# A change to a kernel

A Trainium2 kernel in raw Bass. Each change is traced through the code before it is run; then its result is given, and at the end why.

## The inputs

From the reference program:

~~~python
D_MODEL = 1024
BATCH = 1
SEQ = 512
DEPTH = 2
SSM_GROUP = 16
N_GROUPS = D_MODEL // SSM_GROUP
SSM_STATE = 64
N_HEADS = 16
HEAD_DIM = D_MODEL // N_HEADS
ATTN_DIM = N_HEADS * HEAD_DIM
D_FF = 4 * D_MODEL
Q_BLOCK = 128
N_A_LAYERS = DEPTH // 2
N_B_LAYERS = DEPTH - N_A_LAYERS
RMS_EPS = 1e-6
DT_MIN = 1e-3
DT_MAX = 1e-1
DEPTH_2 = 1
MEM_LEN = 256
DIFF_HEADS = 8
DIFF_HEAD_DIM = 64
DIFF_V_DIM = 2 * DIFF_HEAD_DIM
DIFF_QK_WIDTH = DIFF_HEADS * 2 * DIFF_HEAD_DIM
DIFF_WIDTH = DIFF_HEADS * DIFF_V_DIM
CONV_WIDTH = D_MODEL
CONV_K = 3
MEM_HEADS = 4
MEM_HEAD_DIM = 256
MEM_WIDTH = MEM_HEADS * MEM_HEAD_DIM
N_BRANCH = 3
D_FF_2 = 4 * D_MODEL
NORM_EPS = 1e-6
MASK_VALUE = -1e30
SPLIT_SIZES = (DIFF_QK_WIDTH, DIFF_QK_WIDTH, DIFF_WIDTH, 3 * CONV_WIDTH, MEM_WIDTH, N_BRANCH * D_MODEL)
SPLIT_POINTS = tuple(int(v) for v in np.cumsum(SPLIT_SIZES)[:-1])
PROJ_WIDTH = int(sum(SPLIT_SIZES))
_drawn_inputs = setup_inputs
def setup_inputs(seed=0):
    out = dict(first_inputs(seed))
    for name, value in second_inputs(seed + 1).items():
        if name != "x":
            out[name + "_2"] = value
    return out
def setup_inputs(seed=0):
    import zlib
    import numpy as np
    out = dict(_drawn_inputs(seed))
    spreads = {}
    factors = {'ssm_a_re': 64.0,
     'norm_mem_g_2': 8.0,
     'q_norm_g_2': 6.577,
     'k_norm_g_2': 6.163,
     'lam_k1_2': 2.997,
     'lam_q2_2': 24.141,
     'lam_k2_2': 64.0,
     'subln_g_2': 11.855,
     'mq_norm_g_2': 8.0,
     'mk_norm_g_2': 8.0,
     'norm_mlp_g_2': 3.802}
    for name, (base, spread) in spreads.items():
        noise = np.random.default_rng([zlib.crc32(name.encode()), seed]).standard_normal(out[name].shape)
        drawn = base * np.exp(spread * noise) if base else spread * noise
        out[name] = __import__('jax').numpy.asarray(drawn.astype(out[name].dtype))
    for name, factor in factors.items():
        out[name] = (out[name] * factor).astype(out[name].dtype)
    return out
~~~

## The kernel

This version passes the check below. Parts that the changes do not touch are left out, as marked.

~~~python
import math
from contextlib import ExitStack
import numpy as np
import concourse.bass as bass
from concourse import mybir
F32 = mybir.dt.float32
F32R = mybir.dt.float32r
BF16 = mybir.dt.bfloat16
ACT = mybir.ActivationFunctionType
ALU = mybir.AluOpType
AX = mybir.AxisListType
P = 128
D = 1024
L = 512
KC = D // P
# ... lines 16 to 18 left out
EPS = 1e-6
# ... lines 20 to 30 left out
HEADS = 16
HD = 64
DH = 8
# ... lines 34 to 45 left out
FIRST, COUNT, NSLAB = {}, dict(STAGES), 0
for _n, _c in STAGES:
    FIRST[_n] = NSLAB
    NSLAB += _c
RAW = 4
# ... lines 51 to 56 left out
class Slab:
    def __init__(self, at, idx, it, body):
        self.at, self.idx, self.it, self.body = at, idx, it, body
    def done(self, d=0):
        n = self.at + d + 1
        return n if self.it is None else self.it * self.body + n
    def raw_full(self, d=0):
        n = 16 * ((self.at + d) // RAW + 1)
        return n if self.it is None else self.it * (16 * self.body // RAW) + n
    def chunk(self, per=1):
        n = self.idx // per
        return n if self.it is None else self.it * (self.body // per) + n
# ... lines 69 to 73 left out
        self.n, self.it, self.per = {}, None, {}
    def up(self, sem, by=1):
        self.n[sem] = self.n.get(sem, 0) + by
        return self.now(sem)
    def now(self, sem, d=0):
# ... lines 79 to 81 left out
    before = {s: cnt.n.get(s, 0) for s in per}
    with eng.Fori(0, times) as it:
        cnt.it, cnt.per = it, per
        yield it
        cnt.it, cnt.per = None, {}
# ... lines 87 to 89 left out
def slabs(eng, cnt, name, per, body=4, peel=0):
    first, count = FIRST[name], COUNT[name]
    if first + count == NSLAB:
        peel = count // body
    for s in range(min(peel * body, count)):
        yield Slab(first + s, s, None, 0)
    turns = count // body - peel
    if count % body or turns < 2:
        for s in range(peel * body, count):
            yield Slab(first + s, s, None, 0)
        return
    for it in loop(eng, cnt, turns, per):
        for s in range(body):
            yield Slab(first + peel * body + s, peel * body + s, it, body)
def two_blocks(nc, a):
    ctx = ExitStack()
    base = 16512
    KB = 1024
    def at(name, off, shape, dt=F32):
        return nc.alloc_sbuf_tensor_at(name, [P] + list(shape), dt, offset=base + off)
    R = at("resid", 0, [KC, L])
    raw = at("w_raw", 16 * KB, [RAW, D])
    WH = at("w_hi", 32 * KB, [2, D], F32R)
    WL = at("w_lo", 40 * KB, [2, D], F32R)
# ... lines 114 to 117 left out
    XH, XL = at("x_hi", P1 * KB, [KC, L], F32R), at("x_lo", (P1 + 16) * KB, [KC, L], F32R)
    AH, AL = at("a_hi", P2 * KB, [KC, L], F32R), at("a_lo", (P2 + 16) * KB, [KC, L], F32R)
# ... lines 120 to 132 left out
    FZ, FS, FT, ONES16 = (at(n, (P3 + 24 + 2 * i) * KB, [L]) for i, n in enumerate(("f_z", "f_s", "f_t", "f_one")))
# ... lines 134 to 151 left out
    S = ss("ssm_s", G * NK * 4, [G, NK])
# ... lines 153 to 187 left out
    RB = sm("rms", [L])
    T, T2, SQ, ACC, PSQ = (sm(n, [L]) for n in ("t", "t2", "sq", "acc", "psq"))
# ... lines 190 to 221 left out
    with ctx:
        LIN = [pb("lin0"), pb("lin1")]
# ... lines 224 to 227 left out
        TRP = ctx.enter_context(nc.psum_tensor("tr", [P, 2 * 512], F32))
        TR = [TRP[:, 0:512], TRP[:, 512:1024], pb("tr2")]
        AUX = TR[2]
# ... lines 231 to 242 left out
        def slot(sl):
# ... lines 244 to 247 left out
            return WH[:, b, :], WL[:, b, :], LIN[b]
        def sem(name):
            return ctx.enter_context(nc.semaphore(name))
        s_raw = [sem(f"raw_full{i}") for i in range(RAW)]
        s_hi, s_lo = sem("w_hi_done"), sem("w_lo_done")
        s_used, s_evac = sem("slab_used"), sem("slab_evac")
        s_x, s_hid = sem("x_ready"), sem("hid_ready")
        s_t, s_h = sem("t_ready"), sem("h_ready")
        s_step, s_astep, s_pstep = sem("dve_step"), sem("act_step"), sem("pool_step")
        s_in = [sem(f"in{i}") for i in range(7)]
        s_out = sem("out_written")
        s_ss, s_ms, s_v, s_rt = sem("sumsq_ready"), sem("meansq_ready"), sem("var_ready"), sem("root_ready")
        s_sig, s_sq, s_tp = sem("sig_ready"), sem("square_ready"), sem("transposed")
        s_const = sem("consts_ready")
        s_sqh = sem("square_hi")
        s_pad, s_rows, s_frow = sem("fox_padded"), sem("f_rows"), [sem(f"f_ready{par}") for par in range(2)]
        s_qk, s_vt = sem("fox_qk_ready"), sem("fox_v_ready")
        s_dup, s_fold, s_sum = sem("fox_copies"), sem("fox_folded"), sem("fox_summed")
        s_sc, s_mx, s_e, s_p = sem("scores_done"), sem("max_ready"), sem("exp_ready"), sem("probs_ready")
        s_ph, s_pl, s_o, s_oh = sem("probs_hi"), sem("probs_lo"), sem("attn_out"), sem("attn_hi")
        s_tab, s_b0, s_cl, s_wt, s_wtt, s_wi = (sem(n) for n in ("tables_ready", "b0_ready", "cl_ready", "wt_ready", "wt_transposed", "wi_ready"))
        s_k, s_kp, s_vk, s_vr, s_yk = (sem(n) for n in ("kernels_done", "kp_ready", "inflow_done", "inflow_read", "within_done"))
        s_mt = [sem(f"mt_full{i}") for i in range(2)]
        s_u, s_usq, s_usum = (sem(n) for n in ("u_ready", "u_squares", "u_sum"))
        s_pow, s_xt, s_kd = (sem(n) for n in ("powers_ready", "power_tables", "kp_d_added"))
        s_state, s_y2, s_z = (sem(n) for n in ("states_ready", "y2_done", "z_ready"))
        s_zd, s_zb = ([sem(f"{n}{i}") for i in range(ZP)] for n in ("z_dram", "zb_full"))
        s_mg = sem("merged_ready")
        s_memin = sem("mem_in")
        s_cols, s_me, s_mex = sem("cols_in"), sem("mem_early_in"), sem("mem_scaled")
        s_mw = [sem(f"mem_w{i}") for i in range(RAW)]
        s_mu, s_mread, s_mst, s_kvr = sem("mem_slab_used"), sem("mem_pair_read"), sem("mem_stored"), sem("mem_kv_raw_in")
        s_keym, s_keyr, s_krt, s_kt, s_ksq, s_km, s_kroot, s_kn, s_khi, s_vhi, s_mkv = (sem(n) for n in (
            "key_means", "key_root", "key_rms_ready", "mem_k_scaled", "mem_k_squared", "mem_k_means", "mem_k_root",
            "mem_k_normed", "mem_k_hi", "mem_v_hi", "mem_kv_ready"))
        s_xq, s_xsum, s_xcomb = sem("x_squared"), sem("x_sums_ready"), sem("x_sums_combined")
        s_gfm, s_rnorm = sem("final_mix_ready"), sem("resid_normed")
# ... lines 285 to 294 left out
        def _(sp):
            def load(slot, slab, full):
                sp.dma_start(raw[:, slot, :], a["w"][bass.ds(slab, 1), :, :].rearrange("a p n -> (a p) n")).then_inc(full, 16)
# ... lines 298 to 306 left out
            def mem_load(i):
                if i >= RAW:
                    sp.wait_ge(s_mu, i - RAW + 1)
                sp.dma_start(raw[:, i % RAW, :], a["w_mem"][i]).then_inc(s_mw[i % RAW], 16)
# ... lines 311 to 335 left out
            def z_load(h):
                sp.wait_ge(s_zd[h], 16 * CH)
                sp.dma_start(ZB[:, h * KC // ZP:(h + 1) * KC // ZP, :],
                             a["z"][h * D // ZP:(h + 1) * D // ZP].rearrange("(n p) t -> p n t", p=P)).then_inc(s_zb[h], 16)
# ... lines 340 to 350 left out
            def loads(first, last):
                with sp.Fori(first // RAW, last // RAW) as it:
                    for s in range(RAW):
                        sp.wait_ge(s_lo, it * RAW + (s + 1 - RAW))
# ... lines 355 to 367 left out
            for n in range(first, last):
                sp.wait_ge(s_lo, n - RAW + 1)
                load(n % RAW, n, s_raw[n % RAW])
                pair, j = divmod(n - qkv0 - 6, 3)
# ... lines 372 to 374 left out
            for n in range(NSLAB // RAW * RAW, NSLAB):
                sp.wait_ge(s_lo, n - RAW + 1)
# ... lines 377 to 382 left out
        def _(pe):
            c = Counts()
            def linear(sl, xh, xl, cols=L, mid=None, ready=None, mid_at=3):
                wh, wl, bank = slot(sl)
                pe.wait_ge(s_lo, sl.done())
                if sl.at >= 2 and bank in LIN:
                    pe.wait_ge(s_evac, sl.done(-2))
                out = bank[:, 0:cols]
                for k in range(KC):
                    if ready is not None:
                        pe.wait_ge(s_x, ready(k))
                    if isinstance(mid, dict):
                        if k in mid:
                            mid[k]()
                    elif k == mid_at and mid is not None:
                        mid()
                    w = slice(k * P, (k + 1) * P)
                    nc.tensor.matmul(out, wh[:, w], xh[:, k, 0:cols], start=(k == 0), stop=False)
                    nc.tensor.matmul(out, wh[:, w], xl[:, k, 0:cols], start=False, stop=False)
                    last = nc.tensor.matmul(out, wl[:, w], xh[:, k, 0:cols], start=False, stop=(k == KC - 1))
                last.then_inc(s_used, 1)
# ... lines 404 to 406 left out
            def chunks(n=KC, per=1):
                x0 = c.now(s_x)
                c.up(s_x, n)
                return lambda k: x0 + per * (k + 1)
            def stage(name, xh, xl, cols=L, ready=None, norm=False, mid=None, mid_at=3):
                first = ready is not None
                second = None
                for sl in slabs(pe, c, name, {}, peel=int(first)):
                    if second is not None:
                        linear(sl, xh, xl, cols, second, None, 2)
                    else:
                        linear(sl, xh, xl, cols, mid if first else None, ready if first else None, mid_at)
                    second = mean_square if first and norm else None
                    first = False
            mem_at = [0]
            def memory(n):
                for i in range(mem_at[0], mem_at[0] + n):
                    slab, k = divmod(i, KC)
                    pair, half = divmod(slab, 2)
# ... lines 426 to 486 left out
            def within(b):
                pe.wait_ge(s_mt[b % 2], 16 * CH * (b // 2 + 1))
                if WB[b] in MB_OF:
                    pe.wait_ge(s_mread, max(p for p in range(MEM_PAIRS - 1) if MB_OF[p] is WB[b]) + 1)
# ... lines 491 to 495 left out
            def outflow(b):
                for part in range(1, len(PARTS)):
                    if b * GB == PARTS[part - 1]:
                        pe.wait_ge(s_state, part)
# ... lines 500 to 526 left out
            def glu_part(sl, chunks_of):
                pe.wait_ge(s_lo, sl.done())
# ... lines 529 to 534 left out
                if chunks_of[-1] == KC - 1:
                    last.then_inc(s_used, 1)
# ... lines 537 to 544 left out
            def mlp(name):
# ... lines 546 to 548 left out
                for part in ("up0", "up1", "down0", "up2", "down1", "up3", "down2", "down3"):
# ... lines 550 to 553 left out
                    else:
                        pe.wait_ge(s_hid, hid0 + KC * (q + 1))
# ... lines 556 to 558 left out
            def to_keys(name, xh, xl, cols=L, blocks=TB, first=None, behind=None):
                def turn(t, x_seen):
                    pe.wait_ge(s_x, x_seen)
                    for b in range(blocks):
                        last = nc.tensor.transpose(TR[0][:, b * P:(b + 1) * P], t[:, b * P:(b + 1) * P], ident[:])
                    last.then_inc(s_tp, 1)
                before = None
                for sl in slabs(pe, c, name, {s_x: 4}, peel=1):
                    def mid():
                        pe.wait_ge(s_evac, sl.done(-1))
                        turn((T, T2)[(sl.idx + 1) % 2], c.now(s_x, -1))
                    linear(sl, xh, xl, cols, mid if before else first)
                    if behind is not None and before is None:
                        behind()
                    before = sl
                    c.up(s_x)
                def last_turn():
# ... lines 576 to 582 stand in the diff
                for qb in (q for bank in BANKS for q in bank):
                    n = (qb + 1) * P
                    out = CS[qb]
                    q = slice(qb * P, (qb + 1) * P)
                    nc.tensor.matmul(out, FQA[:, par, q], FKA[:, par, 0:n], start=True, stop=False)
                    last = nc.tensor.matmul(out, FQB[:, par, q], FKB[:, par, 0:n], start=False, stop=True)
# ... lines 589 to 610 left out
            def fox_scores(h):
                pair, par = h // 2, h % 2
                pe.wait_ge(s_frow[par], 16 * 4 * (pair + 1))
                pe.wait_ge(s_qk, 4 * pair + 3 + par)
                pe.wait_ge(s_dup, 4 * pair + 3 + par)
                causal_scores(par)
# ... lines 617 to 639 left out
            def fox_o_part(sl, chunks_of):
                if chunks_of[0] == 0:
                    pe.wait_ge(s_lo, sl.done())
                    if sl.idx < 2:
# ... lines 644 to 648 left out
                    nc.tensor.matmul(bank[:], wh[:, w], QH[:, k, :], start=(k == 0), stop=False)
                    nc.tensor.matmul(bank[:], wh[:, w], QL[:, k, :], start=False, stop=False)
                    last = nc.tensor.matmul(bank[:], wl[:, w], QH[:, k, :], start=False, stop=(k == KC - 1))
                if chunks_of[-1] == KC - 1:
                    last.then_inc(s_used, 1)
# ... lines 654 to 660 stand in the diff
            for pair in range(HEADS // 2):
# ... lines 662 to 668 stand in the diff
                fox_scores(2 * pair + 1)
                pe.wait_ge(s_sum, 2 * pair)
                pe.wait_ge(s_vt, pair + 1)
                causal_transposes(F_E[0])
                if more:
                    linear(nxt[1], AH, AL, mid=lambda: probs_out(pair, 0), mid_at=5)
                else:
                    fox_o_part(early[1], range(5))
                    probs_out(pair, 0)
                    fox_o_part(early[1], range(5, KC - 1))
                pe.wait_ge(s_sum, 2 * pair + 1)
# ... lines 680 to 689 left out
                if more:
                    fox_scores(2 * pair + 2)
                    pe.wait_ge(s_evac, nxt[2].done())
# ... lines 693 to 700 left out
            def final_mean_squares():
                pe.wait_ge(s_xcomb, 1)
                nc.tensor.matmul(AUX[:], onesd, SQ[:], start=True, stop=True).then_inc(s_ms, 1)
                nc.tensor.matmul(TR[1][:], onesd, ACC[:], start=True, stop=True).then_inc(s_ms, 1)
            def qk_sums(out, hi, lo):
                pe.wait_ge(s_sqh, c.up(s_sqh, 2))
# ... lines 707 to 709 left out
            def square_sums(out, ones, hi, start=True, stop=True):
                pe.wait_ge(s_sqh, c.up(s_sqh, 2))
# ... lines 712 to 747 left out
                pe.wait_ge(s_e, c.up(s_e, TB))
                dif_scores(0, 1)
            tail = query_keys(chunks(), first_scores)
            c.up(s_x, 2 * KC)
            tail = to_keys("dif_v", XH, XL, first=tail, behind=second_scores)
# ... lines 753 to 759 stand in the diff
                causal_transposes(D_E[0])
                pe.wait_ge(s_e, c.up(s_e, TB))
                if h + 1 < DH:
                    dif_scores(h + 1, 0)
                linear(Slab(FIRST["conv"] + 3 * h + 2, 3 * h + 2, None, 0), XH, XL)
                pe.wait_ge(s_pl, c.up(s_pl, 3))
                causal_values(TR[0], VH2, VL2, D_PH, D_PL, slice(h * P, (h + 1) * P))
                if h + 1 < DH:
                    pe.wait_ge(s_e, c.up(s_e, TB))
                    dif_scores(h + 1, 1)
            c.up(s_x, 2 * DH)
            def last_head():
                pe.wait_ge(s_x, c.now(s_x))
# ... lines 773 to 779 stand in the diff
                    else:
                        linear(sl, xh, xl)
            mixed("dif_o", QH, QL)
            mean_square(ML)
            for mb in range(MB):
                last = nc.tensor.matmul(TR[1][:, mb * HD:(mb + 1) * HD], ACC[:, mb * P:(mb + 1) * P], onesd[:, 0:HD],
                                        start=(mb == 0), stop=(mb == MB - 1))
            last.then_inc(s_keym, 1)
            def key_means():
                pe.wait_ge(s_ksq, c.up(s_ksq))
                for j in range(2):
                    last = nc.tensor.matmul(AUX[:, 0:ML], onesd, KSQ[:, j * ML:(j + 1) * ML], start=(j == 0), stop=(j == 1))
# ... lines 792 to 818 left out
            tail = mem_queries(first_mem_scores)
# ... lines 820 to 847 left out
        def _(act):
            c = Counts()
            def split_hi(sl):
# ... lines 851 to 853 left out
                if sl.at >= 0:
                    act.wait_ge(s_used, sl.done())
                nc.scalar.activation(WH[:, b, :], raw[:, r, :], ACT.Copy).then_inc(s_hi, 1)
            def early_hi(n):
                act.wait_ge(s_raw[n % RAW], 16 * (n // RAW + 1))
                nc.scalar.activation(WH34[:, EARLY[n], :], raw[:, n % RAW, :], ACT.Copy).then_inc(s_hi, 1)
            def f32(ap):
                return ap.bitcast(F32)
            def hi(dst, src, scale=1.0):
                nc.scalar.activation(dst, src, ACT.Copy, scale=scale).then_inc(s_h, 1)
            def root(y, ms, per=D, ready=s_ms):
                act.wait_ge(ready, c.up(ready))
                i = PERS.index(per) if per else len(PERS)
                nc.scalar.activation(y, ms, ACT.Abs_reciprocal_sqrt, bias=epsc[:, i:i + 1]).then_inc(s_rt, 1)
                c.up(s_rt)
            def root_and_half_square(y, ms, t, per):
                root(y, ms, per)
                act.wait_ge(s_rt, c.now(s_rt))
                nc.scalar.activation(t, y, ACT.Square, scale=0.5 ** 0.5).then_inc(s_rt, 1)
                c.up(s_rt)
            act.dma_start(T2[:, 0:5 * G], a["ssm_s"]).then_inc(s_in[0], 16)
# ... lines 875 to 887 left out
            def mem_read(p):
# ... lines 889 to 893 left out
                nc.scalar.activation(mem_stage[p], MB_OF[p][:], ACT.Copy).then_inc(s_mread, 1)
            top, bot = slice(0, NS), slice(NS, P)
            act.wait_ge(s_pow, 1)
            for first, x, y in ((0, XT, YT), (1, XTP, YTP)):
                if first:
                    act.wait_ge(s_in[2], 16)
                    act.wait_ge(s_me, 16)
                    for k in range(KC):
                        nc.scalar.activation(ME[:, k, :], ME[:, k, :], ACT.Copy, scale=vec["memg"][:, k:k + 1]).then_inc(s_mex, 1)
# ... lines 903 to 1012 left out
            hd = slice(0, HEADS)
# ... lines 1014 to 1039 left out
            def causal_hi(dst):
                act.wait_ge(s_tp, c.up(s_tp))
                for bank, n in ((0, L), (1, L), (2, 2 * P)):
                    nc.scalar.activation(dst[:, bank * L:bank * L + n], TR[bank][:, 0:n], ACT.Copy).then_inc(s_ph, 1)
            FOLD = (SQ, PSQ)
            def fox_fold(par):
                act.wait_ge(s_o, c.up(s_o))
                nc.scalar.activation(FOLD[par][0:HD, :], TR[0][HD:P, :], ACT.Copy).then_inc(s_fold, 1)
            def fox_out(par, ch):
                act.wait_ge(s_sum, 2 * ch + par + 1)
                nc.scalar.activation(QH[HALF[par], ch, :], ACC[HALF[par], :], ACT.Copy).then_inc(s_oh, 1)
# ... lines 1051 to 1093 left out
            nc.scalar.activation(lam2[:], lam2[:], ACT.Exp).then_inc(s_rt, 1)
# ... lines 1095 to 1101 left out
            def squares(src, i=0):
                nc.scalar.activation((SQH, SQH2)[i][:], src[:], ACT.Square).then_inc(s_sqh, 1)
                nc.scalar.activation((SQ, SQ2)[i][:], src[:], ACT.Square).then_inc(s_sqh, 1)
# ... lines 1105 to 1109 left out
            def qk_hi(i):
                act.wait_ge(s_t, c.up(s_t))
# ... lines 1112 to 1133 left out
            def mem_queries(before_last):
                def group_his(g):
                    for i in range(2 * g, 2 * g + 2):
                        act.wait_ge(s_t, c.up(s_t))
# ... lines 1138 to 1150 left out
                root_and_half_square(ACC[:], AUX[:], T2[:], 2 * P)
                group_his(KC // 2 - 1)
            def dif_out(n):
                act.wait_ge(s_t, c.up(s_t))
                hi(QH[:, n, :], T[:])
            for h in range(DH):
                conv = [Slab(FIRST["conv"] + 3 * h + i, 3 * h + i, None, 0) for i in range(3)]
# ... lines 1158 to 1176 stand in the diff
                if i == 0:
                    act.wait_ge(s_evac, FIRST["conv"] + COUNT["conv"])
                    act.wait_ge(s_o, c.now(s_o))
                    act.wait_ge(s_mst, 16 * MEM_PAIRS)
                    act.dma_start(MX[:], a["mem"]).then_inc(s_memin, 16)
# ... lines 1182 to 1187 left out
            def mixed(name, b):
                for sl in slabs(act, c, name, {s_mg: 2}, peel=1):
                    split_hi(sl)
                    if sl.idx % 2 == 0:
                        act.wait_ge(s_evac, sl.done())
                        nc.scalar.activation(SQ[:], T[:], ACT.Sigmoid, bias=gain(b, sl.chunk(2))).then_inc(s_sig, 1)
# ... lines 1194 to 1203 left out
            def conv_out():
                act.wait_ge(s_krt, 1)
                for sl in slabs(act, c, "conv_o", {s_mg: 2, s_kt: 1, s_km: 1, s_kn: 1}):
                    split_hi(sl)
                    h = sl.chunk(4)
                    if sl.idx % 2 == 0:
                        act.wait_ge(s_evac, sl.done())
                        nc.scalar.activation(SQ[:], T[:], ACT.Sigmoid, bias=gain("bg1", sl.chunk(2))).then_inc(s_sig, 1)
# ... lines 1212 to 1216 left out
                    if sl.idx % 4 == 1:
                        for mb in range(MB):
                            v = bass.ds(h * 2 * P, 2 * P) if not isinstance(h, int) else slice(2 * h * P, 2 * (h + 1) * P)
                            nc.scalar.activation(MVH[:, mb, v], VR[:, mb, v], ACT.Copy, scale=KEYR[:, mb:mb + 1]).then_inc(s_vhi, 1)
                    if sl.idx % 4 == 2:
                        act.wait_ge(s_km, c.up(s_km))
                        nc.scalar.activation(KACC[:], AUX[:, 0:ML], ACT.Abs_reciprocal_sqrt, bias=epsc[:, 1:2]).then_inc(s_kroot, 1)
                    if sl.idx % 4 == 3:
                        act.wait_ge(s_kn, c.up(s_kn))
                        nc.scalar.activation(heads(MKH, h), heads(KR, h), ACT.Copy).then_inc(s_khi, 1)
# ... lines 1227 to 1234 left out
            for h in range(MH):
                split_hi(Slab(FIRST["mem_g"] + 2 * h, 2 * h, None, 0))
                act.wait_ge(s_tp, c.up(s_tp))
                for kb in range(MB):
                    nc.scalar.activation(M_PH[:, kb, :], TR[kb][:], ACT.Copy).then_inc(s_ph, 1)
# ... lines 1240 to 1242 left out
                for j in range(2):
                    act.wait_ge(s_o, c.up(s_o))
                    nc.scalar.activation(KH[:, 2 * h + j, :], MO[j][:], ACT.Copy).then_inc(s_oh, 1)
# ... lines 1246 to 1255 left out
        def _(dve):
            c = Counts()
            TT, STT, TS = nc.vector.tensor_tensor, nc.vector.scalar_tensor_tensor, nc.vector.tensor_scalar
            def after(ins):
                ins.then_inc(s_step, 1)
                dve.wait_ge(s_step, c.up(s_step))
            def f32(ap):
                return ap.bitcast(F32)
            def split_lo(sl):
# ... lines 1265 to 1271 stand in the diff
            def lo(dst, src, h, ready, scale=1.0):
                dve.wait_ge(s_h, c.up(s_h))
                STT(out=dst, in0=src, scalar=scale, in1=f32(h), op0=ALU.mult, op1=ALU.subtract).then_inc(ready, 1)
                c.up(ready)
            def row(t, n):
# ... lines 1277 to 1282 left out
            def inv_root(y, ms, t, eps=EPS):
                dve.wait_ge(s_rt, c.up(s_rt))
# ... lines 1285 to 1289 left out
            def minus_inv_rms(y, ms, cols, per):
                t = T2[:, 0:cols]
                dve.wait_ge(s_rt, c.up(s_rt, 2))
                after(STT(out=t, in0=ms, scalar=EPS * per / D, in1=t, op0=ALU.add, op1=ALU.mult))
                after(STT(out=y, in0=t, scalar=-1.5, in1=y, op0=ALU.add, op1=ALU.mult))
# ... lines 1295 to 1367 left out
            nc.vector.tensor_reduce(SA["var"], AUX[:].rearrange("p (g k) -> p k g", k=NK), axis=AX.X, op=ALU.add).then_inc(s_v, 1)
            dve.wait_ge(s_rt, c.up(s_rt, 2))
# ... lines 1370 to 1425 left out
            for sl in slabs(dve, c, "glu", {s_sig: 2, s_t: 2, s_h: 2, s_x: 2}, peel=1):
                if sl.idx % 2 == 0:
                    dve.wait_ge(s_used, sl.done())
# ... lines 1429 to 1431 left out
                else:
# ... lines 1433 to 1435 left out
                    TT(T[:], VAL[:], SQ[:], ALU.mult).then_inc(s_evac, 1)
                    dve.wait_ge(s_evac, sl.done())
                    TT(row(R, n), row(R, n), T[:], ALU.add).then_inc(s_t, 1)
                    split_lo(sl)
                    dve.wait_ge(s_t, c.up(s_t))
                    lo(row(XL, n), row(R, n), row(XH, n), s_x, gain("mlp0", n))
            def mlp(name, next_gain):
                hid = ((AH, AL), (QH, QL))
                for part in ("up0", "up1", "down0", "up2", "down1", "up3", "down2", "down3"):
# ... lines 1445 to 1451 stand in the diff
                            first = part == "up0" and sl.idx == 0
                            if first:
                                split_lo(sl)
                                inv_rms(RB[:], AUX[:])
                            TT(T[:], LIN[sl.at % 2][:], RB[:], ALU.mult).then_inc(s_evac, 1)
                            dve.wait_ge(s_evac, sl.done())
                            STT(out=T2[:], in0=T[:], scalar=0.0, in1=T[:], op0=ALU.max, op1=ALU.mult).then_inc(s_t, 1)
                            if not first:
                                split_lo(sl)
                            dve.wait_ge(s_t, c.up(s_t))
                            h, l = hid[q % 2]
                            lo(row(l, n), T2[:], row(h, n), s_hid)
# ... lines 1464 to 1474 stand in the diff
                for sl in slabs(dve, c, name, {s_h: 4, s_x: 4}, peel=int(behind is not None)):
                    dve.wait_ge(s_used, sl.done())
                    TT((T, T2)[sl.idx % 2][:, 0:cols], LIN[sl.at % 2][:, 0:cols], rb, ALU.mult).then_inc(s_evac, 1)
                    split_lo(sl)
                    if behind is not None and sl.idx == 0:
                        behind()
                    s = bass.ds(sl.chunk() * P, P)
                    lo(l[:, 0:blocks, s], TR[0][:, 0:cols].rearrange("p (b d) -> p b d", b=blocks), h[:, 0:blocks, s], s_x)
            split_lo(Slab(FIRST["fox_f"], 0, None, 0))
            inv_rms(RB[:], AUX[:])
            def fox_evac(j, scale):
                sl = Slab(FIRST["fox_qkv"] + j, j, None, 0)
                dve.wait_ge(s_used, sl.done())
                dve.wait_ge(s_qk, c.now(s_qk))
                dve.wait_ge(s_dup, c.now(s_dup))
                STT(out=T[:], in0=LIN[sl.at % 2][:], scalar=scale, in1=RB[:], op0=ALU.mult, op1=ALU.mult).then_inc(s_evac, 1)
# ... lines 1491 to 1494 left out
            def fox_k_lo():
                for par in range(2):
                    lo(FKB[HALF[par], par, :], T[HALF[par], :], FKA[HALF[par], par, :], s_qk)
                c.up(s_dup, 2)
            def fox_weights(j):
                split_lo(Slab(FIRST["fox_qkv"] + j, j, None, 0))
            def fox_value(j):
                sl = Slab(FIRST["fox_qkv"] + j, j, None, 0)
                dve.wait_ge(s_used, sl.done())
                dve.wait_ge(s_vt, c.now(s_vt))
                TT(T2[:], LIN[sl.at % 2][:], RB[:], ALU.mult).then_inc(s_evac, 1)
                split_lo(sl)
# ... lines 1507 to 1514 stand in the diff
            fox_evac(0, HD ** -0.5)
            dve.wait_ge(s_rt, c.up(s_rt))
            TS(FT[hd, :], FT[hd, :], 1.0, None, ALU.add).then_inc(s_v, 1)
            fox_weights(0)
            dve.wait_ge(s_rt, c.up(s_rt))
            after(STT(out=FS[hd, :], in0=FZ[hd, :], scalar=0.0, in1=FT[hd, :], op0=ALU.min, op1=ALU.subtract))
            after(nc.vector.tensor_tensor_scan(out=FT[hd, :], data0=ONES16[hd, :], data1=FS[hd, :], initial=0.0,
                                               op0=ALU.mult, op1=ALU.subtract))
            after(nc.vector.tensor_copy(FNH, FT[hd, :]))
            after(TT(FNL, FT[hd, :], f32(FNH), ALU.subtract))
            TS(FPH, f32(FNH), -1.0, None, ALU.mult)
# ... lines 1526 to 1533 stand in the diff
                    dve.wait_ge(s_sc, c.up(s_sc))
                    for qb in bank:
                        i = nc.vector.tensor_tensor_reduce(CS[qb], CS[qb], maskw[:, L - (qb + 1) * P:], scale=-1.0, scalar=3.0e38,
                                                           op0=ALU.add, op1=ALU.min, accum_out=mx[:, comp, qb:qb + 1])
                    i.then_inc(s_mx, 1)
            def causal_lo(h, l):
                for bank, n in ((0, L), (1, L), (2, 2 * P)):
                    dve.wait_ge(s_ph, c.up(s_ph))
                    s = slice(bank * L, bank * L + n)
                    TT(l[:, s], TR[bank][:, 0:n], f32(h[:, s]), ALU.subtract).then_inc(s_pl, 1)
# ... lines 1544 to 1550 left out
            def fox_sum(par):
                dve.wait_ge(s_fold, c.up(s_fold))
                dve.wait_ge(s_x, c.now(s_x))
                TT(ACC[HALF[par], :], TR[0][0:HD, :], FOLD[par][0:HD, :], ALU.add).then_inc(s_sum, 1)
            def fox_out(par, ch):
                dve.wait_ge(s_oh, c.up(s_oh))
                TT(QL[HALF[par], ch, :], ACC[HALF[par], :], f32(QH[HALF[par], ch, :]), ALU.subtract).then_inc(s_x, 1)
# ... lines 1558 to 1594 left out
            def residual(name, g, together=0):
                def added(sl):
                    n = sl.chunk()
                    dve.wait_ge(s_used, sl.done())
# ... lines 1599 to 1625 left out
            dve.wait_ge(s_rt, c.up(s_rt))
# ... lines 1627 to 1632 left out
            STT(out=SQ[:], in0=ACC[:], scalar=EPS, in1=PSQ[:], op0=ALU.mult, op1=ALU.add).then_inc(s_xcomb, 1)
# ... lines 1634 to 1636 left out
            def norm_resid(n):
                STT(out=R[:, n, :], in0=R[:, n, :], scalar=gain("final", n), in1=PSQ[:], op0=ALU.mult, op1=ALU.mult).then_inc(s_rnorm, 1)
            def query_evac(slab, buf):
                dve.wait_ge(s_used, slab + 1)
                split_read()
                TT(buf[:], LIN[slab % 2][:], RB[:], ALU.mult).then_inc(s_evac, 1)
            def query_norm(ms, bufs, gains, per, slab):
                minus_inv_rms(ACC[:], ms[:], L, per)
                dve.wait_ge(s_evac, slab + 1)
                for b, g in zip(bufs, gains):
                    STT(out=b[:], in0=b[:], scalar=col[g], in1=ACC[:], op0=ALU.mult, op1=ALU.mult).then_inc(s_t, 1)
                    c.up(s_t)
            def query_keys(before_last):
# ... lines 1650 to 1655 left out
                def qk_square_lo(i):
                    dve.wait_ge(s_sqh, 2 * (i + 1))
                    TT((SQL, SQL2)[i % 2][:], (SQ, SQ2)[i % 2][:], f32((SQH, SQH2)[i % 2][:]), ALU.subtract).then_inc(s_sq, 1)
# ... lines 1659 to 1681 left out
            def behind_first_values():
                causal_max(1)
                dve.wait_ge(s_rt, resid_root)
                refine(PSQ[:], TR[1][:], ACC[:], EPS)
            keys("dif_v", RB[:], VH2, VL2, behind=behind_first_values)
            def dif_probs():
                dve.wait_ge(s_e, c.up(s_e, 2 * TB))
                after(nc.vector.reciprocal(rs[:], sums[:]))
                after(TS(rs[:, 1, :], rs[:, 1, :], nlam[:], None, ALU.mult))
                for qb in (q for bank in BANKS for q in bank):
                    s = slice(E_OFF[qb], E_OFF[qb] + (qb + 1) * P)
                    after(TS(D_E[0][:, s], D_E[0][:, s], rs[:, 0, qb:qb + 1], None, ALU.mult))
                    STT(out=D_E[0][:, s], in0=D_E[1][:, s], scalar=rs[:, 1, qb:qb + 1], in1=D_E[0][:, s],
                        op0=ALU.mult, op1=ALU.add).then_inc(s_p, 1)
            def dif_norm():
                minus_inv_rms(ACC[:], AUX[:], L, 2 * HD)
                dve.wait_ge(s_oh, c.up(s_oh))
                STT(out=T[:], in0=T[:], scalar=col["sub"], in1=ACC[:], op0=ALU.mult, op1=ALU.mult).then_inc(s_t, 1)
                c.up(s_t)
            def dif_lo(n):
                lo(QL[:, n, :], T[:], QH[:, n, :], s_x)
            for h in range(DH):
# ... lines 1704 to 1717 stand in the diff
                split_lo(conv[1])
# ... lines 1719 to 1724 stand in the diff
                after(STT(out=y[:, 1:], in0=u[:, 0:L - 1], scalar=gain("cw1", h), in1=y[:, 1:], op0=ALU.mult, op1=ALU.add))
                after(STT(out=y[:, 2:], in0=u[:, 0:L - 2], scalar=gain("cw0", h), in1=y[:, 2:], op0=ALU.mult, op1=ALU.add))
                dve.wait_ge(s_used, conv[2].done())
                TT(y, LIN[conv[2].at % 2][:], y, ALU.mult).then_inc(s_evac, 1)
                split_lo(conv[2])
                dve.wait_ge(s_evac, conv[2].done())
                TT(y, y, RB[:], ALU.mult).then_inc(s_t, 1)
                c.up(s_t)
                lo(KL[:, h, :], y, KH[:, h, :], s_x)
            dif_norm()
            dif_lo(DH - 1)
            def mixed(name, first=False):
                per = {s_sig: 2, s_mg: 2}
                for sl in slabs(dve, c, name, per):
                    dve.wait_ge(s_used, sl.done())
                    if sl.idx % 2 == 0:
                        split_read()
                        TT(T[:], LIN[sl.at % 2][:], RB[:], ALU.mult).then_inc(s_evac, 1)
                        split_lo(sl)
# ... lines 1744 to 1746 left out
                    if first:
                        TT(row(M, n), LIN[sl.at % 2][:], SQ[:], ALU.mult).then_inc(s_evac, 1)
# ... lines 1749 to 1752 left out
                    TT(T2[:], LIN[sl.at % 2][:], SQ[:], ALU.mult).then_inc(s_evac, 1)
                    split_lo(sl)
                    dve.wait_ge(s_evac, sl.done())
                    TT(row(M, n), row(M, n), T2[:], ALU.add).then_inc(s_mg, 1)
# ... lines 1757 to 1765 left out
            def conv_out():
                for sl in slabs(dve, c, "conv_o", {s_sig: 2, s_mg: 2, s_kroot: 1, s_khi: 1, s_vhi: 2, s_step: 3}):
                    dve.wait_ge(s_used, sl.done())
                    h, n = sl.chunk(4), sl.chunk(2)
                    if sl.idx % 2 == 0:
                        split_read()
                        TT(T[:], LIN[sl.at % 2][:], RB[:], ALU.mult).then_inc(s_evac, 1)
                    else:
                        dve.wait_ge(s_sig, c.up(s_sig))
                        TT(T2[:], LIN[sl.at % 2][:], SQ[:], ALU.mult).then_inc(s_evac, 1)
                    split_lo(sl)
                    if sl.idx % 2:
                        dve.wait_ge(s_evac, sl.done())
                        TT(row(M, n), row(M, n), T2[:], ALU.add).then_inc(s_mg, 1)
# ... lines 1780 to 1782 left out
                    if sl.idx % 4 == 1:
                        for mb in range(MB):
                            v = bass.ds(h * 2 * P, 2 * P) if not isinstance(h, int) else slice(2 * h * P, 2 * (h + 1) * P)
                            dve.wait_ge(s_vhi, c.up(s_vhi))
                            STT(out=MVL[:, mb, v], in0=VR[:, mb, v], scalar=KEYR[:, mb:mb + 1], in1=f32(MVH[:, mb, v]),
                                op0=ALU.mult, op1=ALU.subtract).then_inc(s_mkv, 1)
# ... lines 1789 to 1797 left out
                    if sl.idx % 4 == 3:
                        dve.wait_ge(s_khi, c.up(s_khi))
                        TT(heads(MKL, h), heads(KR, h), f32(heads(MKH, h)), ALU.subtract).then_inc(s_mkv, 2)
# ... lines 1801 to 1808 left out
            def mem_gate(i):
                sl = Slab(FIRST["mem_g"] + i, i, None, 0)
                dve.wait_ge(s_used, sl.done())
                TT(MG[i][:], LIN[sl.at % 2][:], RB[:], ALU.mult).then_inc(s_evac, 1)
# ... lines 1813 to 1838 left out
            for h in range(MH):
# ... lines 1840 to 1849 left out
                for j in range(2):
                    dve.wait_ge(s_oh, c.up(s_oh))
                    TT(KL[:, 2 * h + j, :], MO[j][:], f32(KH[:, 2 * h + j, :]), ALU.subtract).then_inc(s_x, 1)
                    c.up(s_x)
            for n in range(KC):
                sl = Slab(FIRST["mem_o"] + n, n, None, 0)
                dve.wait_ge(s_used, sl.done())
# ... lines 1857 to 1870 left out
        def _(pool):
            c = Counts()
            g_ = nc.gpsimd
            def after(ins):
                ins.then_inc(s_pstep, 1)
                pool.wait_ge(s_pstep, c.up(s_pstep))
# ... lines 1877 to 1935 left out
            for n in range(KC):
                pool.wait_ge(s_t, c.up(s_t))
                square_sum(R[:, n, :], n)
            pool.sem_inc(s_ss, 1)
            def residual_squares(stage):
                for n in range(KC):
                    pool.wait_ge(s_evac, FIRST[stage] + n + 1)
# ... lines 1943 to 1957 left out
            def square_lo(hi):
                pool.wait_ge(s_sqh, c.up(s_sqh, 2))
                g_.tensor_tensor(SQL[:], SQ[:], hi[:].bitcast(F32), ALU.subtract).then_inc(s_sq, 1)
# ... lines 1961 to 1971 left out
def kernel(**inputs):
# ... lines 1973 to 1976 left out
    def cols(w):
        return w.reshape(KC, P, -1, P).transpose(2, 1, 0, 3).reshape(-1, P, D)
    def weave(*parts):
        return np.stack(parts, axis=1).reshape(-1, P, D)
    def mlp(w1, w2):
        up, down = cols(w1), [cols(w2[q * D:(q + 1) * D]) for q in range(QUARTERS)]
        ups = [up[q * KC:(q + 1) * KC] for q in range(QUARTERS)]
        return [ups[0], ups[1], down[0], ups[2], down[1], ups[3], down[2], down[3]]
    glu = cols(x["ssm_w_glu"][0])
# ... lines 1986 to 1991 stand in the diff
        [weave(glu[0:KC], glu[KC:])] + mlp(x["mlp_w1"][0], x["mlp_w2"][0])
        + [cols(forget), weave(cols(x["attn_wq"][0]), cols(kvf[:, 0:D]), cols(kvf[:, D:2 * D])), cols(x["attn_wo"][0])]
        + mlp(x["mlp_w1"][1], x["mlp_w2"][1])
        + [part[0], part[1], part[2], weave(part[3], part[5], part[4]), weave(part[7], cols(x["w_attn_o_2"][0])),
           weave(part[8], cols(x["w_conv_o_2"][0])), part[6],
           part[9], cols(x["w_mem_o_2"][0]), cols(x["w_o_2"][0])]
        + mlp(x["w_mlp_in_2"][0], x["w_mlp_out_2"][0]))
    assert w.shape[0] == NSLAB
    def feat(v):
        return v.reshape(KC, P).T
# ... lines 2002 to 2042 left out
~~~

## The check

Each version is built for the chip and then run in the instruction-level simulator with its race detector on. The run must end, and the outputs must be finite and agree with the reference within bounds. A version can fail by a data race, a semaphore race, a deadlock, NaN or inf, wrong values, a read of memory that it has not written, or a refusal by the build. The simulator fills memory that was never written with NaN and refuses most reads of bytes that still belong to an earlier tile.

## Change 1, to the kernel above

~~~diff
--- before.py
+++ after.py
@@ -576,7 +576,16 @@
                     pe.wait_ge(s_evac, FIRST[name] + COUNT[name])
                     turn(T2, c.now(s_x, -1))
                 return last_turn
-            stage("fox_f", AH, AL, L, chunks(2 * KC, 2))
+            forget = Slab(FIRST["fox_f"], 0, None, 0)
+            forget_ready = chunks(2 * KC, 2)
+            pe.wait_ge(s_lo, forget.done())
+            pe.wait_ge(s_evac, forget.done(-2))
+            for k in range(KC):
+                pe.wait_ge(s_x, forget_ready(k))
+                w = WH[:, forget.at % 2, k * P:(k + 1) * P]
+                nc.tensor.matmul(LIN[forget.at % 2][:], w, AH[:, k, :], start=(k == 0), stop=False)
+                last = nc.tensor.matmul(LIN[forget.at % 2][:], w, AL[:, k, :], start=False, stop=(k == KC - 1))
+            last.then_inc(s_used, 1)
             def prob_place(kb):
                 return [(0, 0, 0), (1, 0, L), (2, 0, 2 * L), (1, 3 * P, L + 3 * P)][kb]
             def causal_scores(par):
@@ -654,7 +663,6 @@
             linear(qkv[0], XH, XL, mid=mean_square, mid_at=1)
             linear(qkv[1], AH, AL)
             linear(qkv[2], AH, AL)
-            fox_scores(0)
             def first_turn():
                 pe.wait_ge(s_evac, qkv[2].done())
                 values_turn()
@@ -662,7 +670,7 @@
                 more = pair + 1 < HEADS // 2
                 nxt = qkv[3 * pair + 3:3 * pair + 6]
                 if more:
-                    linear(nxt[0], XH, XL, mid=None if pair else first_turn, mid_at=4)
+                    linear(nxt[0], XH, XL, mid=None if pair else {2: lambda: fox_scores(0), 6: first_turn})
                 else:
                     fox_o_part(early[0], range(KC - 1))
                 pe.wait_ge(s_e, c.up(s_e, TB))
@@ -753,7 +761,7 @@
             def head_mean_square():
                 square_sums(AUX, onesr, HSQH)
             for h in range(DH):
-                linear(Slab(FIRST["conv"] + 3 * h, 3 * h, None, 0), XH, XL, mid=head_mean_square if h else tail, mid_at=4 if h else 3)
+                linear(Slab(FIRST["conv"] + 3 * h, 3 * h, None, 0), XH, XL, mid=head_mean_square if h else tail, mid_at=5 if h else 3)
                 linear(Slab(FIRST["conv"] + 3 * h + 1, 3 * h + 1, None, 0), XH, XL)
                 if h == 0:
                     pe.wait_ge(s_x, c.now(s_x))
@@ -773,7 +781,7 @@
             def mixed(name, xh, xl):
                 for sl in slabs(pe, c, name, {}, peel=1):
                     if sl.idx % 2 == 0:
-                        linear(sl, XH, XL, mid=head_mean_square if sl.idx == 0 else None, mid_at=4)
+                        linear(sl, XH, XL, mid=head_mean_square if sl.idx == 0 else None, mid_at=6)
                     elif sl.idx == 1:
                         pe.wait_ge(s_x, c.now(s_x, -1))
                         linear(sl, xh, xl, mid=last_head, mid_at=KC - 1)
@@ -1158,19 +1166,20 @@
                 if h:
                     causal_exps(D_E[1], 1)
                     root_and_half_square(ACC[:], AUX[:], T2[:], 2 * HD)
-                    dif_out(h - 1)
                 split_hi(conv[0])
                 split_hi(conv[1])
                 causal_hi(D_PH)
+                if h:
+                    dif_out(h - 1)
                 if h + 1 < DH:
                     causal_exps(D_E[0], 0)
                 split_hi(conv[2])
                 act.wait_ge(s_t, c.up(s_t))
                 hi(KH[:, h, :], CY[:, h, :])
                 act.wait_ge(s_o, c.up(s_o))
-                nc.scalar.activation(T[:], TR[0][:], ACT.Copy).then_inc(s_oh, 1)
                 nc.scalar.activation(HSQH[:], TR[0][:], ACT.Square).then_inc(s_sqh, 1)
                 nc.scalar.activation(SQ[:], TR[0][:], ACT.Square).then_inc(s_sqh, 1)
+                nc.scalar.activation(T[:], TR[0][:], ACT.Copy).then_inc(s_oh, 1)
             root_and_half_square(ACC[:], AUX[:], T2[:], 2 * HD)
             dif_out(DH - 1)
             def memory_in(i):
@@ -1265,7 +1274,12 @@
                 if sl.at + 2 >= NSLAB or sl.it is None and sl.at + 2 in EARLY: return
                 b, r = (sl.at + 2) % 2, (sl.at + 2) % RAW
                 dve.wait_ge(s_hi, sl.done(2))
-                TT(WL[:, b, :], raw[:, r, :], f32(WH[:, b, :]), ALU.subtract).then_inc(s_lo, 1)
+                low = TT(WL[:, b, :], raw[:, r, :], f32(WH[:, b, :]), ALU.subtract)
+                if sl.it is None and sl.at + 2 == FIRST["fox_f"]:
+                    after(low)
+                    packed = [t[:, b, :].rearrange("p (k c) -> p k c", c=P)[:, :, 2 * HEADS:3 * HEADS] for t in (WH, WL)]
+                    low = nc.vector.tensor_copy(packed[0], packed[1])
+                low.then_inc(s_lo, 1)
             def early_lo(n):
                 dve.wait_ge(s_hi, n + 1)
                 TT(WL34[:, EARLY[n], :], raw[:, n % RAW, :], f32(WH34[:, EARLY[n], :]), ALU.subtract).then_inc(s_lo, 1)
@@ -1445,7 +1459,7 @@
                     q = int(part[-1])
                     up = part[:-1] == "up"
                     last = q == QUARTERS - 1
-                    for sl in slabs(dve, c, f"{name}.{part}", {s_t: 4, s_h: 4, s_hid: 4} if up else {s_h: 4 * len(next_gain), s_x: 4 * len(next_gain)} if last else {}, peel=int(part == "up0")):
+                    for sl in slabs(dve, c, f"{name}.{part}", {s_t: 4, s_h: 4, s_hid: 4} if up else {s_h: 4 * len(next_gain), s_x: 4 * len(next_gain)} if last else {}, peel=2 if last and not up and next_gain else int(part == "up0")):
                         dve.wait_ge(s_used, sl.done())
                         n = sl.chunk()
                         if up:
@@ -1464,11 +1478,15 @@
                         else:
                             dve.wait_ge(s_evac, sl.done(-1))
                             TT(row(R, n), row(R, n), LIN[sl.at % 2][:], ALU.add).then_inc(s_evac, 1)
-                            split_lo(sl)
+                            ends = last and next_gain and sl.idx == KC - 1
+                            if not ends:
+                                split_lo(sl)
                             if last and next_gain:
                                 dve.wait_ge(s_evac, sl.done())
                                 for g, h, l in next_gain:
                                     lo(row(l, n), row(R, n), row(h, n), s_x, gain(g, n))
+                            if ends:
+                                split_lo(sl)
                 dve.wait_ge(s_evac, FIRST[name + ".down3"] + KC)
             mlp("mlp1", (("mix1", XH, XL), ("kv", AH, AL)))
             def keys(name, rb, h, l, cols=L, blocks=TB, behind=None):
@@ -1507,8 +1525,10 @@
             f_slab = Slab(FIRST["fox_f"], 0, None, 0)
             hd = slice(0, HEADS)
             dve.wait_ge(s_used, f_slab.done())
-            TT(FZ[hd, :], LIN[f_slab.at % 2][hd, :], RB[hd, :], ALU.mult).then_inc(s_evac, 1)
+            after(nc.vector.tensor_copy(FZ[hd, :], LIN[f_slab.at % 2][2 * HEADS:3 * HEADS, :]))
+            TT(FZ[hd, :], FZ[hd, :], LIN[f_slab.at % 2][hd, :], ALU.add).then_inc(s_evac, 1)
             dve.wait_ge(s_evac, f_slab.done())
+            after(TT(FZ[hd, :], FZ[hd, :], RB[hd, :], ALU.mult))
             after(TS(FZ[hd, :], FZ[hd, :], COLT[hd, 0:1], None, ALU.add))
             STT(out=FS[hd, :], in0=FZ[hd, :], scalar=-1.0, in1=FZ[hd, :], op0=ALU.mult, op1=ALU.max).then_inc(s_v, 1)
             nc.vector.memset(ONES16[hd, :], 1.0)
@@ -1526,8 +1546,8 @@
             TS(FPL, f32(FNL), -1.0, None, ALU.mult).then_inc(s_rows, 1)
             fox_q_lo()
             fox_evac(1, 1.0)
+            fox_weights(1)
             fox_k_lo()
-            fox_weights(1)
             fox_value(2)
             def causal_max(comp=0):
                 for bank in BANKS:
@@ -1704,14 +1724,13 @@
                 conv = [Slab(FIRST["conv"] + 3 * h + i, 3 * h + i, None, 0) for i in range(3)]
                 if h:
                     causal_max(1)
-                    dif_norm()
                 dif_probs()
                 u, y = CU[:, h, :], CY[:, h, :]
                 dve.wait_ge(s_used, conv[0].done())
                 TT(u, LIN[conv[0].at % 2][:], RB[:], ALU.mult).then_inc(s_evac, 1)
                 split_lo(conv[0])
                 if h:
-                    dif_lo(h - 1)
+                    dif_norm()
                 dve.wait_ge(s_used, conv[1].done())
                 dve.wait_ge(s_evac, conv[0].done())
                 TT(u, LIN[conv[1].at % 2][:], u, ALU.mult).then_inc(s_evac, 1)
@@ -1719,6 +1738,8 @@
                 dve.wait_ge(s_evac, conv[1].done())
                 after(TT(u, u, RB[:], ALU.mult))
                 causal_lo(D_PH, D_PL)
+                if h:
+                    dif_lo(h - 1)
                 if h + 1 < DH:
                     causal_max(0)
                 after(TS(y, u, gain("cw2", h), None, ALU.mult))
@@ -1986,6 +2007,7 @@
     kvf = x["w_kvf"]
     forget = np.zeros((D, P), np.float32)
     forget[:, 0:HEADS] = kvf[:, 2 * D:]
+    forget[:, 2 * HEADS:3 * HEADS] = kvf[:, 2 * D:]
     win = cols(x["w_in_2"][0])
     part = [win[i * KC:(i + 1) * KC] for i in range(10)]
     w = np.concatenate(
~~~

### Trace

**1. Hunks in order.**
- H1, PE: `stage("fox_f")` becomes 16 hand-written matmuls, `WH` times `AH`/`AL` into `LIN[at%2]`; the `WL` matmul goes. Waits `s_lo`, `s_evac`, `s_x`; increments `s_used`.
- H2/H3, PE: `fox_scores(0)` moves into `linear(nxt[0])` at k=2, `first_turn` from k=4 to k=6.
- H4/H5, PE: `head_mean_square` moves from k=4 to k=5 (conv) and k=6 (`mixed`); `AUX`, `s_sqh`.
- H6, ACT: `dif_out(h-1)` moves behind `causal_hi(D_PH)`; `T`, `QH`, `s_t`, `s_h`.
- H7, ACT: the `T` copy (`s_oh`) moves behind the two squares (`s_sqh`).
- H8, DVE `split_lo`: for the fox_f slab, `WL` columns 32:48 of each chunk are copied into `WH`; `s_step`, `s_lo`.
- H9/H10, DVE `mlp`: down3 is peeled by 2; the last `split_lo` moves behind the `lo` calls.
- H11, DVE: `FZ` = `LIN` partitions 32:48 + partitions 0:16, then times `RB`.
- H12, DVE: `fox_weights(1)` goes before `fox_k_lo()`.
- H13/H14, DVE: `dif_norm()` moves behind `split_lo(conv[0])`, `dif_lo(h-1)` behind `causal_lo`.
- H15, host: forget weights duplicated at columns 32:48.

**2. H1, waits.** Let F = `FIRST["fox_f"]`. `linear` waited `s_lo >= F+1`, `s_evac >= F-1` and `s_x` at `x0 + 2(k+1)`; all three are kept, and `chunks(2*KC, 2)` still adds 16. With a count of 1, `count % body` is nonzero, so the old slab was also `Slab(F, 0, None, 0)`. `slot` is mostly left out; the DVE side reads `LIN[f_slab.at % 2]`, which matches. `start` at k=0 writes all 128 partitions and 512 columns, one bank.

**3. H8, which call fires.** The slab order puts mlp1.down3 (8 slabs, F-8 to F-1) directly before fox_f. The condition `sl.at + 2 == F` picks slab F-2, idx 6. Is `sl.it` None there? With `peel=2`, `min(2*4, 8) = 8` slabs are peeled and `turns = 0`, so every slab is static. The branch fires once. The per-loop counts go unused, and the `after` count on `s_step` is static. Buffer b = F%2 matches the PE's.

**4. H8, ordering and values.** `after(low)` orders the `WL` write, and its read of `WH`, before the copy that reads `WL` and overwrites `WH`. The ACT write of `WH` is behind `dve.wait_ge(s_hi, sl.done(2))`. `s_lo` rises once, on the copy, so its count is unchanged and the PE sees the packed weights. The next ACT write of `WH[b]` waits `s_used`, which follows that copy. Both operands are F32R in SBUF, partitions 0:128, shape [128, 8, 16]. Output partitions 0:16 hold Wh·(Ah+Al) and 32:48 hold Wl·(Ah+Al). The sum has the old three terms plus Wl·Al, which is closer to exact.

**5. H10.** For idx 7, `split_lo` prepares slab F+1 (`qkv[0]`) after both `lo` calls. It waits `s_hi >= F+2`. Can ACT be stuck behind it? The `lo` calls need only ACT's `hi`, which needs `s_evac` from the add already issued. ACT's order in `mlp` is left out; either order of `split_hi` and `hi` resolves, because `split_hi(F-1)` needs `s_used >= F`, given by the PE. fox_f itself needs `s_lo >= F+1`, from idx 6. The order of `s_lo` increments is unchanged.

**6. H11.** `tensor_copy` reads PSUM partitions 32:48 and writes SBUF 0:16; both start on a quadrant boundary, fp32. The add has one PSUM input and one SBUF input, inside the limit of the Trainium skill, "PSUM — Partial Sum Buffer", of one PSUM tensor input per VectorE instruction. The copy completes through `after`; the add is the last `LIN` reader and carries `s_evac`; `wait_ge(s_evac, f_slab.done())` precedes the `RB` multiply, whose two SBUF inputs both start at partition 0. The first `FZ` write sits behind the same `s_used` wait as before. Every pair is ordered.

**7. H2/H3, deadlock?** Order on PE: qkv[0..2], qkv[3] k=0,1, `fox_scores(0)`, k=2..5, `first_turn`. `linear(qkv[3])` needs `s_lo` from `fox_weights(1)` and `s_evac` from `fox_evac(1)`, both issued in the DVE prologue, which needs nothing of PE beyond `s_used` of qkv[1]. `fox_scores(0)` needs `s_qk >= 3` from `fox_k_lo`, independent of qkv[3]. `first_turn` needs the evacuation in `fox_value(2)`. No cycle in the printed lines. The `CS` banks are defined in lines left out; `fox_value` shows qkv using `LIN`, and whether `CS` overlaps it is not printed. The `start=True` scores leave the open group alone only in another bank.

**8. H12.** `fox_weights(1)` waits `s_hi` for slab qkv[3], which ACT gives after `s_used` of qkv[1]. It now precedes the k `lo`. ACT's k `hi` needs `s_evac` of `fox_evac(1)`, already issued, so ACT reaches `split_hi` in either order. ACT's fox lines are left out. The two calls share no buffer.

**9. H6/H13/H14, counts.** Per h>0 the `s_t` increments are still `dif_norm` then the `y` multiply; ACT waits `dif_out` then `KH`. `s_h` order is `QH` then `KH`, matching `dif_lo` then `lo(KL)`. `s_x` still gets two per head in the same order.

**10. Same hunks, cycles, h=1.** DVE: `dif_probs` needs `s_e` from `causal_exps`, first in ACT's trip. The conv[0] evacuation needs PE's conv[0], whose k=5 mean square needs `s_sqh` from trip 0. `split_lo(conv[0])` needs ACT's `split_hi(conv[0])`, behind `root_and_half_square`, which needs only `s_ms`. `dif_norm` then has `s_rt` and `s_oh`. ACT's `causal_hi` needs `s_tp`, from transposes that need `s_p` of `dif_probs`, now earlier. `dif_out(0)` needs `dif_norm`, which precedes `causal_lo`. `dif_lo(0)` needs `dif_out(0)`, which precedes `causal_exps(D_E[0], 0)` and so does not need `causal_max(0)`. h=7 skips those calls; the tail is unchanged. No cycle.

**11. `T` between heads.** `dif_lo(h-1)` reads `T`; ACT later overwrites it behind `s_o`. `dif_lo` now follows `causal_lo`, so `s_pl` no longer covers it. What does? ACT waits `s_t` for the `y` multiply, issued after `dif_lo`. DVE's queue is strict FIFO per the same PSUM page, so that increment covers the earlier read. ACT's own read in `dif_out` is complete through `s_h` in `lo`, before that `s_t`. `ACC` and `T2` are next written by ACT after it has seen `dif_norm`'s `s_t`.

**12. H7, bank of `TR[0]`.** The `T` copy now reads `TR[0]` after the `s_sqh` increments, so `s_sqh` no longer covers it. The next PE write is `causal_transposes` of h+1. Its waits are left out; it consumes `dif_probs`, which no longer follows `dif_norm`'s `s_oh` wait. `dif_probs` waits `s_e` from `causal_exps(D_E[1], 1)`, issued on ACT after the copy, and ACT's queue is strict FIFO. That chain orders it. For h=7, `mixed` runs `last_head`, whose `s_x` wait follows `dif_lo(7)` and `s_oh`; the PE work printed before it writes `LIN` and `AUX` = `TR[2]`. `SQ` writes keep their waits.

**13. H4/H5.** `AUX` is written later inside the same `linear`, and readers wait `s_ms`. At k=6 of slab 0 in "dif_o", ACT's final root needs nothing beyond it. If `mixed` serves other stages is not printed; the shift is the same there.

**14. Forecast.** No fault follows from the printed lines. The riskiest new access is ACT's overwrite of `T` after the later `dif_lo` read, closed by `act.wait_ge(s_t, c.up(s_t))` before `hi(KH...)`. Next are the `TR[0]` read closed through `s_e`, and the cross-quadrant PSUM copy. The version should pass; a data race is the likeliest alternative.

Verdict before the run: it passes the check (chance of passing: 77 in 100).

### Result

The version failed with a data race.

~~~text
PsumBankConflict: PSUM bank conflict (core 0): PE WRITE(tr2) and the earlier DVE READ(tr2) both use PSUM bank 7, partitions 0-31, and nothing orders them: the earlier instruction is DVE instruction #1361 and engine PE is only synchronized with DVE instructions through #1352.
Prior Instruction I-16035 : DVE TensorScalarPtr wait:S[root_ready]>=44 out=[dt.float32@t2_135_set:[[512, 128], [1, 512]]] in=[dt.float32@tr2_set:[[512, 128], [1, 512]], 0.000000125, dt.float32@t2_135_set:[[512, 128], [1, 512]]] op0=AluOpType.add reverse0=False op1=AluOpType.mult reverse1=False apply_transpose=False is_tensor_scalar_addr=False is_scalar_tensor_tensor=True is_tensor_tensor_scan=False negate_second_output=False  update:S[dve_step]++1
Current Instruction I-6175 :  PE Matmult out=[dt.float32@tr2_set+128:[[512, 128], [1, 128]]] in=[dt.float32@ident_140_set:[[128, 128], [1, 128]], dt.float32@dif_e0_80_set+1024:[[1280, 128], [1, 128]]] start_tensor_calc=True stop_tensor_calc=True is_transpose=True tile_size=(128, 128) tile_position=(0, 0) 
~~~

## Trying a fix

The message sets a PE transpose of `dif_e0` into `tr2` against DVE's #1361, the read of `AUX` in `minus_inv_rms`; PE has synchronized with DVE only through #1352. `AUX` is `TR[2]`. Before the change, `dif_norm()` preceded `dif_probs()`, so the probabilities that PE consumes also vouched for that read. H13 puts `dif_norm()` behind `split_lo(conv[0])`, later than `dif_probs()`. Step 13 checked only readers waiting for `s_ms`, not the next writer.

PE needs proof of the read before `causal_transposes`. DVE's evacuation of conv[1] follows `dif_norm()` and raises `s_evac` to `FIRST["conv"] + 3 * h + 2`. Waiting for it keeps the new order; moving `dif_norm()` back would undo it. After the last head, the `s_x` wait in `last_head` already follows `dif_lo(DH - 1)`.

~~~diff
--- before.py
+++ after.py
@@ -764,4 +764,6 @@
                 linear(Slab(FIRST["conv"] + 3 * h, 3 * h, None, 0), XH, XL, mid=head_mean_square if h else tail, mid_at=5 if h else 3)
                 linear(Slab(FIRST["conv"] + 3 * h + 1, 3 * h + 1, None, 0), XH, XL)
+                if h:
+                    pe.wait_ge(s_evac, FIRST["conv"] + 3 * h + 2)
                 if h == 0:
                     pe.wait_ge(s_x, c.now(s_x))
~~~

The new count is reached only after `dif_norm()` has read `AUX`, so every transpose of that head follows the read. No cycle appears: the evacuation needs conv[1], already issued by PE, plus ACT's root and `split_hi(conv[0])`, both ahead of `causal_hi`. No semaphore count changes. The remaining risk is a second fault further on, in the moved `T` accesses or in left-out waits. Chance of passing: 85 in 100.

The patched version passed the check.

The run confirms that the wait orders the transposes after the `AUX` read; the patched version was not run on a chip. The patch cures the fault, and keeps every hunk. It asks a little more than needed: DVE's `s_oh` wait, the `T` multiply and the conv[1] evacuation now also precede the transposes, so that overlap is given up. That the probabilities "vouched" for the read rests on the left-out wait in `causal_transposes`, likely `s_p`.

## Why change 1 failed

The rule is from the Trainium skill, "PSUM — Partial Sum Buffer": two engines on one bank × quadrant need a semaphore between them. On a chip an overlap raises `PSUM_COLLISION`, and transposes that land first replace the first `2 * P` columns of the mean square (not run).

Before the change, the `after(...)` in `minus_inv_rms` completed the read before any `s_p` increment of the same trip.

The trace in hindsight. Step 12 came closest: "`dif_probs`, which no longer follows `dif_norm`'s `s_oh` wait". It followed that lost order for `TR[0]` only. The same step named `AUX` as `TR[2]`, and the printed loop `((0, L), (1, L), (2, 2 * P))` in `causal_hi` shows that bank 2 receives transposes. `minus_inv_rms(ACC[:], AUX[:], L, 2 * HD)` shows that the moved call reads that bank.

Step 1 listed no buffers for H13/H14, and step 11 checked `T`, `ACC` and `T2` but not `AUX`. Step 13, "readers wait `s_ms`", covers write before read, not the next overwrite. Step 14, "No fault follows from the printed lines", does not hold: the printed lines show the exposed read, and the message shows that no left-out wait closes it. "The version should pass" is false, and its ranking missed the exposed access. The run of the patched version showed no second fault; the `T` accesses of step 11 stand unchanged there, while the `TR[0]` read of step 12 gains a further order through `s_oh` and `s_evac`.

To carry over. When a call that reads or writes a PSUM bank moves behind a semaphore increment that another engine waits on, list every bank it touches, resolve aliases such as `AUX = TR[2]`, and find for each the wait that holds back that engine's next access to the same bank and quadrant.
